# A change to a kernel

A Trainium2 kernel in raw Bass. Each change is traced through the code before it is run; then its result is given, and at the end why.

## The inputs

From the reference program:

~~~python
D_MODEL = 1024
BATCH = 1
SEQ = 256
DEPTH = 2
GRID_W = 64
CTX_LEN = 256
A_WIDTH = D_MODEL // 4
A_GROUPS = 4
A_GDIM = A_WIDTH // A_GROUPS
CHUNK = 128
B_HEAD_DIM = 64
B_HEADS = (D_MODEL // 2) // B_HEAD_DIM
B_KV_HEADS = B_HEADS // 4
B_WIDTH = B_HEADS * B_HEAD_DIM
WINDOW = 128
BLOCK = 128
C_V_DIM = 64
C_QK_DIM = C_V_DIM // 2
C_HEADS = (D_MODEL // 4) // C_V_DIM
C_WIDTH = C_HEADS * C_V_DIM
Q_BLOCK = 128
MIX_WIDTH = A_WIDTH + B_WIDTH + C_WIDTH
PROJ_SIZES = (2 * A_WIDTH, B_WIDTH, B_KV_HEADS * B_HEAD_DIM, B_KV_HEADS * B_HEAD_DIM,
              C_HEADS * 2 * C_QK_DIM, C_HEADS * 2 * C_QK_DIM, C_WIDTH)
PROJ_WIDTH = sum(PROJ_SIZES)
D_FF = 256 * ((8 * D_MODEL // 3 + 255) // 256)
CONV_W = 3
ROPE_BASE = 10000.0
EPS = 1e-6
N_MIXERS = 2
N_HEADS = 8
KV_HEADS = 2
GROUP = N_HEADS // KV_HEADS
HEAD_DIM = D_MODEL // N_HEADS
Q_DIM = N_HEADS * HEAD_DIM
KV_DIM = KV_HEADS * HEAD_DIM
AXIS_DIM = HEAD_DIM // 2
AXIS_PAIRS = AXIS_DIM // 2
D_FF_2 = 2816
def setup_inputs(seed=0):
    out = dict(first_inputs(seed))
    for name, value in second_inputs(seed + 1).items():
        if name != "x":
            out[name + "_2"] = value
    return out
def setup_inputs(seed=0):
    import zlib
    import numpy as np
    out = dict(_drawn_inputs(seed))
    spreads = {}
    factors = {'b_ada': 3.798,
     'norm1_g': 8.0,
     'norm2_g': 8.0,
     'a_bs': 8.0,
     'b_qnorm': 8.0,
     'b_knorm': 8.0,
     'b_sink': 8.0,
     'c_qnorm': 8.0,
     'c_knorm': 8.0,
     'c_lam': 8.0,
     'c_subln': 56.928,
     'conv_b': 8.0,
     'g_pre_mix_2': 3.428,
     'g_post_mix_2': 21.528,
     'g_post_ffn_2': 23.712,
     'g_q_2': 21.843,
     'g_k_2': 23.475,
     'b_pool_2': 64.0,
     'pool_scale_2': 29.264,
     'conv_b_2': 28.447,
     'b_mod_2': 3.312,
     'g_pre_ffn_2': 7.162}
    for name, (base, spread) in spreads.items():
        noise = np.random.default_rng([zlib.crc32(name.encode()), seed]).standard_normal(out[name].shape)
        drawn = base * np.exp(spread * noise) if base else spread * noise
        out[name] = __import__('jax').numpy.asarray(drawn.astype(out[name].dtype))
    for name, factor in factors.items():
        out[name] = (out[name] * factor).astype(out[name].dtype)
    return out
~~~

## The kernel

This version passes the check below. Parts that the changes do not touch are left out, as marked.

~~~python
import math
from contextlib import ExitStack
import numpy as np
import concourse.bass as bass
from concourse import mybir
F32, F32R, BF16 = mybir.dt.float32, mybir.dt.float32r, mybir.dt.bfloat16
ALU = mybir.AluOpType
ACT = mybir.ActivationFunctionType
AX = mybir.AxisListType
P = 128
D = 1024
KT = D // P
# ... lines 13 to 16 left out
NLAYER = 4
IS_L = [True, True, False, False]
TN = [512, 512, 512, 256]
TT = [512, 256, 256, 256]
LAM_INIT = [0.8 - 0.6 * math.exp(-0.3 * i) for i in range(2)]
NEG = -float(2 ** 100)
NPROJ = [16, 16, 12, 4]
# ... lines 24 to 27 left out
LAYER_BLOCKS = [NPROJ[l] + NOUT[l] + NUP + NDOWN for l in range(NLAYER)]
BASE = [sum(LAYER_BLOCKS[:l]) for l in range(NLAYER + 1)]
# ... lines 30 to 32 left out
TPROJ = [17, 16, 12, 8]
LAYER_TILES = [TPROJ[l] + NOUT[l] + NUP + KT for l in range(NLAYER)]
TBASE = [sum(LAYER_TILES[:l]) for l in range(NLAYER + 1)]
# ... lines 36 to 40 left out
L_QK = ["ck0", "ck1", "cq0", "cq1", "bk", "bq0", "bq1", "bq2", "bq3"]
S_PROJ = ["k0", "k1"] + [f"q{h}" for h in range(8)] + ["v0", "v1"]
S_QK = ["k0", "k1"] + [f"q{h}" for h in range(8)]
# ... lines 44 to 81 left out
def qk_kind(l, name):
    if IS_L[l]:
        kind = name[0]
# ... lines 85 to 87 left out
def stat_cols(l):
# ... lines 89 to 91 left out
    for n in names:
        kind, nh, nt, _ = qk_kind(l, n)
# ... lines 94 to 98 left out
def build(nc, A):
    ctx = ExitStack()
    with ctx:
# ... lines 102 to 125 left out
        NT = sb("NT", [P, 2, 512], at=yat + 4096)
# ... lines 127 to 164 left out
        VV = sb("VV", [P, 4, 384], at=w0 + 51200)
        AU = sb("AU", [P, 2, 512], at=w0 + 57344)
        AV = sb("AV", [P, 4, 256], at=w0 + 61440)
        OT = sb("OT", [P, 4, 768], at=w0 + 65536)
        TAB = sb("TAB", [P, 1536], at=w0 + 77824)
        WST = sb("WST", [P, 4, P], at=w0 + 83968)
        BS = sb("BS", [P, 2, P], at=w0 + 86016)
# ... lines 172 to 183 left out
        banks = [ctx.enter_context(nc.psum_tensor(f"B{i}", [P, 512], F32)) for i in range(8)]
        GB, MODP, STAT, RB = banks[4], banks[5], banks[6], banks[7]
        def sem(name):
            return ctx.enter_context(nc.semaphore(name))
# ... lines 188 to 190 left out
        hi_done, lo_done, blk_used, drained = sem("hi_done"), sem("lo_done"), sem("blk_used"), sem("drained")
# ... lines 192 to 204 left out
        qsq, qstat, qrs, qrr, qre, qrb, qnorm, qrot, qrope, chain = (
            sem("qsq"), sem("qstat"), sem("qrs"), sem("qrr"), sem("qre"), sem("qrb"), sem("qnorm"), sem("qrot"),
            sem("qrope"), sem("chain"))
        vn_ready, amix, amul, a_hi, bfc = sem("vn_ready"), sem("amix"), sem("amul"), sem("a_hi"), sem("bfc")
        qc_hi, qc_lo, av_rs = sem("qc_hi"), sem("qc_lo"), sem("av_rs")
        stacked = [sem(f"stacked{q}") for q in range(4)]
        sc_mm, nm_done, p_done, pd_done, pt_mm, pt_ev, pv_mm = (sem("sc_mm"), sem("nm_done"), sem("p_done"),
                                                                sem("pd_done"), sem("pt_mm"), sem("pt_ev"),
                                                                sem("pv_mm"))
# ... lines 214 to 255 left out
        qk_names = [L_QK, L_QK, S_QK]
        def items(l):
            out, grp = [], 0
            for qt in range(TT[l] // P):
                for h in range(8):
                    val = lambda kt, h=h: SV[:, kt, P * (h // 4):P * (h // 4) + P]
                    out.append(dict(h=h, qt=qt, keys=(0, 512), q=2 + h, k=h // 4, val=val, grp=grp, n=len(out),
                                    last=h % 4 == 3, first=h % 4 == 0))
# ... lines 264 to 268 left out
        def slots(l):
            out, nq = [], TT[l] // P
            for j in range(8 * nq):
                qt, h, kind = j // 8, j % 8 // 2, "cb"[j % 2]
                S = dict(j=j, kind=kind, qt=qt, h=h, keys=(0, 512) if qt < 2 else (256, 512), u=2 * j, first=h == 0,
                         last=h == 3, grp=2 * qt + (kind == "b"), n=[3 * (j // 2)])
# ... lines 275 to 289 left out
        OB = {"c": banks[6], "b": banks[7]}
# ... lines 291 to 296 left out
        def proj_tiles(l):
            names, out, b = proj_names[l], [], 0
            while b < len(names):
# ... lines 300 to 307 left out
                for q in range(0, nq, per):
                    out.append(dict(b=b, name=name, blocks=blocks, qs=list(range(q, q + per)), last=q + per == nq))
                b += blocks
            assert len(out) == TPROJ[l]
            return out
# ... lines 313 to 318 stand in the diff
            return [q if 0 <= q < nqk else None for q in (slot - 1, slot - (3 if IS_L[l] else 2))]
        def mixes(l):
            nq = TT[l] // P
            return ([("b", qt, banks[(0, 1, 4)[qt] if qt < nq - 1 else 5]) for qt in range(nq)]
                    + [("c", h, banks[6 + h]) for h in range(nq // 2)])
        STEPS = [None, None, {4 * j + 8: [j] for j in range(4)}]
        MIXES = [mixes(0), mixes(1)]
        NMIX = [len(MIXES[0]), len(MIXES[1]), 4]
        assert mt_base == [0, NMIX[0], NMIX[0] + NMIX[1]]
        def mix_out(l, j, T):
            kind, k, bank = MIXES[l][j]
# ... lines 330 to 332 left out
        OUT_BANKS = [[2, 3, 0, 1], [2, 3, 0, 1], [0, 1, 2, 3]]
# ... lines 334 to 404 left out
        def _(gp):
# ... lines 406 to 416 left out
            def tables(l):
                if l:
                    gp.wait_ge(blk_used, BASE[l])
# ... lines 420 to 440 left out
            def proj(l):
                for i in range(NSLOT[l]):
# ... lines 443 to 446 left out
                    root, _ = lagged(l, i)
# ... lines 448 to 500 left out
        def _(act):
            act_f = nc.scalar.activation
            def hi_split(n4, s, kts):
                act.wait_ge(raw_ready[s], 16 * n4 + 16)
                if not (isinstance(n4, int) and n4 == 0):
                    act.wait_ge(blk_used, 4 * n4 - 3 + s)
                act_f(WH[s][:, 0:kts, :], RAW[s][:, 0:kts, :], ACT.Copy).then_inc(hi_done, 1)
            def ahead(n):
                if n + 4 < BASE[NLAYER]:
                    hi_split((n + 4) // 4, (n + 4) % 4, block_kts(n + 4))
            def row_out(g):
# ... lines 512 to 519 left out
                act_f(ROW[:], GB[:], ACT.Copy).then_inc(gb_ev, 1)
            def first_squares(kt):
# ... lines 522 to 525 left out
                act_f(SQ[:, kt % 2, :] if kt else ACC[:], X[:, kt, :], ACT.Square).then_inc(acc_sq, 1)
            def late_squares(key, c):
                l, which = key
                r = ROUND[key]
                if which[0] == "p":
                    act.wait_ge(drained, TBASE[l] + 2 * c + 2)
# ... lines 532 to 536 left out
                act_f(SQ[:, c % 2, :].rearrange("p (a b) -> p a b", b=256), src, ACT.Square).then_inc(sq_ready, 2)
            def roots(key):
# ... lines 539 to 544 left out
                act_f(RS[:, 0:nt], STAT[:, 0:nt], ACT.Sqrt, scale=1.0 / D, bias=epsc).then_inc(rs_ready, 1)
# ... lines 546 to 575 left out
            def warm(func):
                act_f(WARM[:, warmed[0]:warmed[0] + 1], epsc, func)
                warmed[0] += 1
            def tile_squares(l, which, m, a, bank):
# ... lines 580 to 582 left out
                first = isinstance(m, int) and m == 0
# ... lines 584 to 586 left out
                if not IS_L[l]:
                    act_f(out, bank[:, 0:t], ACT.Square).then_inc(acc_sq, 1)
                    return
                act.wait_ge(drained, (TOUT0[l] if which == "out" else TDOWN0[l]) + m + 1)
                if isinstance(m, int):
                    act_f(out, X[:, m, 0:t], ACT.Square).then_inc(acc_sq, 1)
                else:
                    act_f(SQ[:, a:a + 1, 0:t], X[:, bass.ds(m, 1), 0:t], ACT.Square).then_inc(acc_sq, 1)
            warmed = [0]
            def proj(l):
# ... lines 597 to 599 left out
                for i in range(NSLOT[l]):
                    q = i - QS[l]
                    if IS_L[l] and 0 <= q - 4 < 4:
                        k, t = q - 4, proj_tokens(l, L_QK[q - 4])
                        act.wait_ge(qnorm, nq + k + 1)
                        for h in range(2 * (k % 2), 2 * (k % 2) + 2):
                            act_f((SCKH if k < 2 else SCQ)[:, h, 0:t], QC[k][:, 0:t], ACT.Copy).then_inc(qc_hi, 1)
                    if IS_L[l] and q == 2:
# ... lines 608 to 616 stand in the diff
                        else:
                            part += 1
                            act.wait_ge(tile_mm, part)
                        if name in qk_names[l]:
                            if nq + q >= 2:
                                act.wait_ge(qstat, nq + q - 1)
                            act_f(SQ[:, q % 2, 0:t], bank[:, 0:t], ACT.Square).then_inc(qsq, 1)
                            act_f(qk_tile(l, q)[:, 0:t], bank[:, 0:t], ACT.Copy, scale=vec(l, qk_kind(l, name)[3])
                                  ).then_inc(drained, 1)
                        elif name[:2] == "au":
                            act_f(AU[:, int(name[2]), 0:t], bank[:, 0:t], ACT.Gelu_apprx_tanh).then_inc(drained, 1)
                        else:
                            to = {"bv": VV, "av0": AV, "v0": SV}[name]
                            nqs, w = len(T["qs"]), P * T["blocks"]
                            act_f(to[:, T["qs"][0]:T["qs"][0] + nqs, :],
                                  bank[:, 0:nqs * w].rearrange("p (a b) -> p a b", b=w),
                                  ACT.Gelu_apprx_tanh if name == "av0" else ACT.Copy).then_inc(drained, 1)
                    root, _ = lagged(l, i)
                    if root is not None:
                        name = qk_names[l][root]
                        kind, nh, nt, _ = qk_kind(l, name)
                        c, w = col[name], nh * nt
# ... lines 639 to 645 stand in the diff
                        row_out({(0, 7): 1, (0, 15): 2, (1, 5): 5, (2, 8): 7}[l, i])
                    if IS_L[l] and i == 5:
                        act.wait_ge(tab_in[l], 48)
                        for k in range(3):
                            src = ident if k == 0 else TAB[:, LT[f"mask{k - 1}"]:LT[f"mask{k - 1}"] + P]
                            ins = act_f(BFC[:, k, :], src, ACT.Copy)
                        ins.then_inc(bfc, 1)
            def copy_pt(l, i, nk):
# ... lines 654 to 656 left out
                act_f(PTS[:, i % 2, 0:nk], banks[2 + i % 2][:, 0:nk], ACT.Copy).then_inc(pt_ev, 1)
            def weave(l):
                S, nq = SLOTS[l], TT[l] // P
                ub, ib = total(NUNIT, l), total(NITEM, l)
                def exps(s):
# ... lines 662 to 670 left out
                    if s["kind"] == "b" and s["last"]:
                        g = s["qt"]
                        act.wait_ge(sink_in, g + 1 + (4 if l else 0))
                        act_f(SM[:, 8 * g:8 * g + 8], SM[:, 8 * g:8 * g + 8], ACT.Exp).then_inc(sink_exp, 1)
                def gated_hi(b):
                    act.wait_ge(amul, 2 * l + b + 1)
                    act_f(HH[:, b, 0:TT[l]], AU[:, b, 0:TT[l]], ACT.Copy).then_inc(a_hi, 1)
# ... lines 678 to 681 left out
                def mix_hi(j):
                    out, src = mix_out(l, j, HH)
                    act.wait_ge(mt_mm, mt_base[l] + j + 1)
                    if MIXES[l][j][0] == "c":
                        ins = act_f(out, src, ACT.Copy, scale=LAM[:, l, 3:4])
                    else:
                        ins = act_f(out, src, ACT.Copy)
                    ins.then_inc(m_hi, 1)
                for j in range(len(S) + 2):
                    if j >= 2:
                        s = S[j - 2]
                        for i in s["n"]:
# ... lines 694 to 701 stand in the diff
                for j in range(nq - 1, NMIX[l]):
                    mix_hi(j)
            def attention(l):
                its = ITEMS[l]
                ub, ib = total(NUNIT, l), total(NITEM, l)
                def exps(it):
# ... lines 708 to 711 left out
                    act_f(PB[:, u % 4, :], SBANK[u % 3][:], ACT.Exp, bias=SM[:, 320 + u:321 + u], scale=-1.0,
                          accum_out=SM[:, 384 + u:385 + u]).then_inc(p_done, 1)
                def mix_hi(j):
                    qt, c, n, m = mix_groups(l)[j]
                    act.wait_ge(mt_mm, mt_base[l] + j + 1)
                    act_f(HH[:, m:m + n, P * qt:P * qt + P], banks[5][:].rearrange("p (a b) -> p a b", b=P),
                          ACT.Copy).then_inc(m_hi, 1)
                for j in range(len(its) + 8):
                    if 2 <= j < len(its) + 2:
# ... lines 721 to 726 stand in the diff
                for m in range(NOUT[l]):
                    n = OUT0[l] + m
                    bank = banks[OUT_BANKS[l][m % 4]]
                    if m == 6:
                        warm(ACT.Sqrt)
                    if not IS_L[l]:
                        act.wait_ge(blk_used, n + 1)
                        tile_squares(l, "out", m, m % 2, bank)
                        act_f(YB[:, m, :], bank[:, 0:256], ACT.Copy, scale=DER[:, 2, m, 0:1]).then_inc(drained, 1)
# ... lines 736 to 739 left out
            def w_up(l):
                t = TT[l]
                def body(i, last):
                    for j in range(2):
# ... lines 744 to 752 left out
                        act.wait_ge(blk_used, 4 * n4 + s0 + 1)
                        act_f(yg, banks[s0][:, 0:t], ACT.Identity, scale=g_w(1), bias=cbg).then_inc(affine, 1)
                        split(n4, s0, last)
                        act.wait_ge(drained, TUP0[l] + 4 * i + s0 + 1)
                        act_f(yg, yg, ACT.Silu).then_inc(silu_done, 1)
                        act.wait_ge(blk_used, 4 * n4 + s0 + 2)
                        if IS_L[l]:
# ... lines 760 to 763 left out
                            act_f(yv, banks[s0 + 1][:, 0:t], ACT.Identity, scale=v_w, bias=cbv).then_inc(affine, 1)
# ... lines 765 to 767 left out
                        else:
                            act.wait_ge(drained, TUP0[l] + 4 * i + s0 + 2)
                        mid = MIDH[t][:, pair, :] if isinstance(i, int) else MIDH[t][:, bass.ds(pair, 1), :]
                        act_f(mid, yv if isinstance(i, int) else Y[:, 2 * j + 1:2 * j + 2, 0:t], ACT.Copy).then_inc(
# ... lines 772 to 776 left out
            def w_down(l):
                def body(i, last):
                    if last:
                        warm(ACT.Sqrt)
                    for a in range(2):
                        for s in range(4):
                            n4 = DOWN0[l] // 4 + 2 * i + a
                            act.wait_ge(blk_used, 4 * n4 + s + 1)
                            if s == 3 and not IS_L[l]:
# ... lines 786 to 792 left out
                                act_f(yb, src, ACT.Copy, scale=gate).then_inc(drained, 1)
# ... lines 794 to 805 left out
            act_f(CV[:, 0:4 * KT], CV[:, 0:4 * KT], ACT.Silu).then_inc(cv_ready, 1)
            for l in range(2):
                act.wait_ge(lam_dots, l + 1)
                act_f(LAM[:, l, 0:2], LAM[:, l, 0:2], ACT.Exp).then_inc(lam_exp, 1)
# ... lines 810 to 814 left out
            for l in range(NLAYER):
# ... lines 816 to 823 left out
                else:
                    act.wait_ge(gw_used, unit_index(10, 3) + 1)
                    for g in range(4):
                        act.wait_ge(pooled, g + 1)
                        act_f(HH[:, 2 * g:2 * g + 2, 0:256], HG[:, 2 * g:2 * g + 2, :], ACT.Copy).then_inc(pool_hi, 1)
# ... lines 829 to 840 left out
        def _(dve):
            v = nc.vector
            links = [0]
            def link(ins):
                ins.then_inc(chain, 1)
                links[0] += 1
                dve.wait_ge(chain, links[0])
# ... lines 848 to 851 left out
            def ahead(n):
                if n + 4 < BASE[NLAYER]:
                    lo_split((n + 4) // 4, (n + 4) % 4, block_kts(n + 4))
            def mod_apply(g, second):
# ... lines 856 to 859 left out
                v.tensor_tensor(m, m, t, ALU.add).then_inc(mod_add, 1)
# ... lines 861 to 876 left out
            def norm(key):
# ... lines 878 to 886 left out
                if which[0] == "p":
# ... lines 888 to 901 left out
                    def add_back(c):
                        dve.wait_ge(post_t, base // 2 + c + 1)
                        x = X[:, 2 * c:2 * c + 2, 0:256]
                        v.tensor_tensor(x, x, NORM[256][:, 2 * (c % 2):2 * (c % 2) + 2, :], ALU.add).then_inc(resid, 2)
# ... lines 906 to 942 left out
            def proj(l):
# ... lines 944 to 946 left out
                def v_squares():
                    n = TT[l] // P
                    dve.wait_ge(drained, TBASE[l] + QS[l])
                    v.tensor_tensor(AVS[:, 0:n, :], AV[:, 0:n, :], AV[:, 0:n, :], ALU.mult).then_inc(av_sq, 1)
                    dve.wait_ge(av_sq, 2 * l + 1)
                    v.tensor_reduce(SM[:, 240:240 + 4 * n], AVS[:, 0:n, :].rearrange("p a (g c) -> p (a g) c", c=64),
                                    AX.X, ALU.add).then_inc(av_sq, 1)
                def v_means():
                    n = TT[l] // P
                    dve.wait_ge(av_rs, l + 1)
                    link(v.reciprocal(SM[:, 224:224 + 4 * n], SM[:, 104:104 + 4 * n]))
# ... lines 958 to 963 stand in the diff
                    dve.wait_ge(qrot, nq + q + 1)
                    x = qk_tile(l, q)[:, 0:256]
                    v.tensor_tensor(NT[:, q % 2, 0:256], banks[3][:, 0:256], TAB[:, tab[ss]:tab[ss] + 256], ALU.mult)
                    link(v.tensor_tensor(x, x, TAB[:, tab[cc]:tab[cc] + 256], ALU.mult))
                    v.tensor_tensor(x, x, NT[:, q % 2, 0:256], ALU.add).then_inc(qrope, 1)
                for i in range(NSLOT[l]):
                    root, norm_q = lagged(l, i)
                    k = i - QS[l] - 4
# ... lines 972 to 978 left out
                    if norm_q is not None:
                        nt = qk_kind(l, names[norm_q])[2]
                        dve.wait_ge(qrb, nq + norm_q + 1)
                        dve.wait_ge(qrope, nq + norm_q + 1)
                        x = qk_tile(l, norm_q)[:, 0:nt * P]
                        v.tensor_tensor(x, x, RB[:, 0:nt * P], ALU.mult).then_inc(qnorm, 1)
                    if root is not None:
                        if root == 0:
                            dve.wait_ge(tab_in[l], 48 if IS_L[l] else 16)
                        rope(root)
                    if root is not None:
                        _, nh, nt, _ = qk_kind(l, names[root])
                        c = col[names[root]]
                        dve.wait_ge(qrs, nq + root + 1)
# ... lines 993 to 999 stand in the diff
                        mod_apply({(0, 10): 1, (1, 4): 4, (1, 9): 5, (2, 11): 7}[l, i], l // 2)
            def weave(l):
                S, nq = SLOTS[l], TT[l] // P
                ub, ib, gbs = total(NUNIT, l), total(NITEM, l), total(NGROUP, l)
                def minima(s):
# ... lines 1005 to 1013 left out
                    if s["kind"] == "b":
# ... lines 1015 to 1017 left out
                        if s["last"]:
                            dve.wait_ge(nm_done, ub + s["u"] + 2)
                            g = s["qt"]
                            v.tensor_tensor(SM[:, 8 * g:8 * g + 8], SM[:, 314 + at:322 + at], vec(l, "sink", 0, 8),
                                            ALU.add).then_inc(sink_in, 1)
                def combine(s):
# ... lines 1024 to 1030 left out
                    v.scalar_tensor_tensor(out=PB[:, u % 4, 0:nk], in0=PB[:, (u + 1) % 4, 0:nk],
                                           scalar=SM[:, 465 + at:466 + at], in1=PB[:, u % 4, 0:nk], op0=ALU.mult,
                                           op1=ALU.add).then_inc(pd_done, 1)
                def group(s):
                    qt, bank = s["qt"], OB[s["kind"]]
                    dve.wait_ge(pv_mm, ib + s["n"][-1] + 1)
                    if s["kind"] == "b":
# ... lines 1038 to 1042 left out
                        v.tensor_tensor(OT[:, qt, 0:512].rearrange("p (h c) -> p h c", c=64),
                                        bank[:, 0:512].rearrange("p (h c) -> p h c", c=64),
                                        SM[:, 64 + 8 * k:72 + 8 * k].unsqueeze(2).broadcast_to((P, 8, 64)),
                                        ALU.mult).then_inc(group_out, 1)
                        return
                    u0 = s["at"] - 6
                    v.tensor_tensor(OT[:, qt, 512:768].rearrange("p (h c) -> p h c", c=64),
                                    bank[:, 0:256].rearrange("p (h c) -> p h c", c=64),
                                    SM[:, 464 + u0:472 + u0:2].unsqueeze(2).broadcast_to((P, 4, 64)),
                                    ALU.mult).then_inc(group_out, 1)
# ... lines 1053 to 1055 left out
                    link(v.tensor_tensor(NT[:, 0, 0:256], OT[:, qt, 512:768], OT[:, qt, 512:768], ALU.mult))
                    v.tensor_reduce(SM[:, 528 + 4 * qt:532 + 4 * qt],
                                    NT[:, 0, 0:256].rearrange("p (h c) -> p h c", c=64), AX.X,
                                    ALU.add).then_inc(c_sq, 1)
                def means():
                    dve.wait_ge(c_rs, l + 1)
                    link(v.reciprocal(SM[:, 560:560 + 4 * nq], SM[:, 544:544 + 4 * nq]))
                    for h in range(nq // 2):
                        o = OT[:, 2 * h:2 * h + 2, 512:768].rearrange("p a (h c) -> p a h c", c=64)
# ... lines 1065 to 1077 stand in the diff
                                    ALU.subtract).then_inc(a_lo, 1)
                def mix_lo(j):
                    out, src = mix_out(l, j, HL)
                    hi = mix_out(l, j, HH)[0].bitcast(F32)
                    dve.wait_ge(m_hi, mt_base[l] + j + 1)
                    if MIXES[l][j][0] == "c":
                        ins = v.scalar_tensor_tensor(out=out, in0=src, scalar=LAM[:, l, 3:4], in1=hi, op0=ALU.mult,
# ... lines 1085 to 1090 left out
                for j in range(len(S) + 4):
                    if j >= 4 and S[j - 4]["last"]:
                        group(S[j - 4])
                    if j < len(S):
# ... lines 1095 to 1104 stand in the diff
                        for k in range(nq - 1):
                            mix_lo(k)
                means()
                for k in range(nq - 1, NMIX[l]):
                    mix_lo(k)
            def attention(l):
# ... lines 1111 to 1116 left out
                def group(it):
# ... lines 1118 to 1121 left out
                    v.tensor_tensor(SOT[:, qt, c:c + 512].rearrange("p (h c) -> p h c", c=P),
                                    OBANK[g % 2][:, 0:512].rearrange("p (h c) -> p h c", c=P),
                                    SM[:, 464 + u0:468 + u0].unsqueeze(2).broadcast_to((P, 4, P)),
                                    ALU.mult).then_inc(group_out, 1)
                def mix_lo(j):
                    qt, c, n, m = mix_groups(l)[j]
                    dve.wait_ge(m_hi, mt_base[l] + j + 1)
                    v.tensor_tensor(HL[:, m:m + n, P * qt:P * qt + P], banks[5][:].rearrange("p (a b) -> p a b", b=P),
                                    HH[:, m:m + n, P * qt:P * qt + P].bitcast(F32), ALU.subtract).then_inc(m_lo, 1)
                for j in range(len(its) + 8):
                    if j < len(its):
                        minima(its[j])
                    if 4 <= j < len(its) + 4 and its[j - 4]["last"]:
# ... lines 1135 to 1140 stand in the diff
                for s in range(segs[TT[l]]):
                    cols = slice(256 * s, 256 * s + 256)
                    if isinstance(m, int):
                        x, g, y = X[:, m, cols], mod(l, part, m, s), bank[:, cols]
                    else:
                        x = X[:, bass.ds(m, 1), cols]
                        g = MOD[:, bass.ds(48 * l + 8 * part + m, 1), s:s + 1].rearrange("p a b -> p (a b)")
                        y = bank[:, cols].unsqueeze(1)
                    ins = v.scalar_tensor_tensor(out=x, in0=y, scalar=g, in1=x, op0=ALU.mult, op1=ALU.add)
                ins.then_inc(drained, 1)
            def accumulate(l, which, m, a):
# ... lines 1152 to 1155 left out
                v.tensor_tensor(ACC[:, 0:t], ACC[:, 0:t], SQ[:, a, 0:t], ALU.add).then_inc(acc_done, 1)
            def w_out(l):
                for m in range(NOUT[l]):
                    if IS_L[l]:
                        dve.wait_ge(blk_used, OUT0[l] + m + 1)
# ... lines 1161 to 1167 left out
            def w_up(l):
# ... lines 1169 to 1172 left out
                def body(i, last):
                    for j in range(2):
# ... lines 1175 to 1182 left out
                        def taps(which):
# ... lines 1184 to 1186 left out
                            v.scalar_tensor_tensor(out=y[:, :, 1:256], in0=b[:, :, 0:255], scalar=w(0, which),
                                                   in1=y[:, :, 1:256], op0=ALU.mult, op1=ALU.add).then_inc(tap0, 1)
                            dve.wait_ge(tap0, affine_base(l) + per * pair + which + 1)
                            v.scalar_tensor_tensor(out=y[:, :, 0:255], in0=b[:, :, 1:256], scalar=w(2, which),
                                                   in1=y[:, :, 0:255], op0=ALU.mult, op1=ALU.add).then_inc(drained, 1)
# ... lines 1192 to 1194 left out
                        if IS_L[l]:
                            taps(1)
                            dve.wait_ge(silu_done, pg + 1)
                            dve.wait_ge(drained, TUP0[l] + 4 * i + s0 + 2)
                            v.tensor_tensor(yv, yv, yg, ALU.mult).then_inc(prod, 1)
                        else:
                            dve.wait_ge(silu_done, pg + 1)
                            dve.wait_ge(blk_used, 4 * n4 + s0 + 2)
                            v.tensor_tensor(yv, banks[s0 + 1][:, 0:t], yg, ALU.mult).then_inc(drained, 1)
# ... lines 1204 to 1213 left out
            def weigh(n):
# ... lines 1215 to 1218 left out
                if n % 16 < 2:
                    v.tensor_scalar(acc, WINV[n % 6][:], c, None, ALU.mult).then_inc(weighed_v, 1)
                else:
                    dve.wait_ge(weighed_v, n - 1)
                    v.scalar_tensor_tensor(out=acc, in0=WINV[n % 6][:], scalar=c, in1=acc, op0=ALU.mult,
                                           op1=ALU.add).then_inc(weighed_v, 1)
            def w_down(l):
                def body(i, last):
                    for a in range(2):
                        for s in range(4):
                            n4 = DOWN0[l] // 4 + 2 * i + a
                            if s == 3 and IS_L[l]:
                                dve.wait_ge(blk_used, 4 * n4 + s + 1)
# ... lines 1232 to 1331 left out
        def _(pe):
            mm = nc.tensor.matmul
# ... lines 1334 to 1344 left out
            def products_tok(s, blocks, bank, qs):
                w = P * blocks
                for j, q in enumerate(qs):
                    cols = slice(P * q, P * q + P)
                    out = bank[:, w * j:w * j + w].rearrange("p (a b) -> p a b", b=P)
                    for k in range(8):
                        wh, wl = WHI[:, s:s + blocks, k, :], WLO[:, s:s + blocks, k, :]
                        mm(out, HH[:, k, cols], wh, start=k == 0, stop=False)
                        mm(out, HH[:, k, cols], wl, start=False, stop=False)
                        ins = mm(out, HL[:, k, cols], wh, start=False, stop=k == 7)
                return ins
# ... lines 1356 to 1420 left out
            def proj(l):
# ... lines 1422 to 1425 left out
                def sums(q):
                    kind, nh, nt, _ = qk_kind(l, names[q])
                    pe.wait_ge(qsq, nq + q + 1)
                    if nq + q:
                        pe.wait_ge(qrs, nq + q)
# ... lines 1431 to 1442 left out
                def rotate(q):
                    kind = qk_kind(l, names[q])[0]
                    c = {"b": LT["perm64"], "c": LT["perm32"], "s": ST["perm128"]}[kind]
                    pe.wait_ge(drained, TBASE[l] + QS[l] + q + 1)
                    if q:
# ... lines 1448 to 1458 stand in the diff
                            ins = products(n % 4, 8, bank, proj_tokens(l, T["name"]),
                                           ready=(nl_ready, base) if i == 0 else None)
                        else:
                            ins = products_tok(n % 4, T["blocks"], bank, T["qs"])
                        if T["last"]:
                            ins.then_inc(blk_used, T["blocks"])
                        else:
                            ins.then_inc(tile_mm, 1)
                    root, spr = lagged(l, i)
                    if root is not None:
                        sums(root)
                        if root == 0:
                            pe.wait_ge(tab_in[l], 48 if IS_L[l] else 16)
                        rotate(root)
                    if (l, i) in ((0, 9), (1, 3), (1, 8), (2, 10)):
                        mod_turn({(0, 9): 1, (1, 3): 4, (1, 8): 5, (2, 10): 7}[l, i])
                    if l == 0 and i < 16:
                        mod_unit(1 + i // 8, i % 8)
                    if l == 2 and i in (2, 4, 7):
# ... lines 1478 to 1483 stand in the diff
                if i >= 2:
                    pe.wait_ge(pt_ev, total(NITEM, l) + i - 1)
                for k in range(nk // P):
                    ins = nc.tensor.transpose(banks[2 + i % 2][:, P * k:P * k + P], PB[:, u % 4, P * k:P * k + P], ident)
                ins.then_inc(pt_mm, 1)
            def weave(l):
                S, nq = SLOTS[l], TT[l] // P
                ub, ib, gbs = total(NUNIT, l), total(NITEM, l), total(NGROUP, l)
                qb = total([9, 9, 10], l)
                def scores(s):
# ... lines 1494 to 1505 left out
                    for k, u in enumerate(us):
                        ins = mm(SB[u % 4][:, 0:b - a], QKB[64 * k:64 * k + 64, 1 + h, P * qt:P * qt + P],
# ... lines 1508 to 1510 left out
                    if qt < 2:
                        c = P * (1 - qt)
                        for u in us:
                            mm(SB[u % 4][:, c:c + P], BFC[:, 0, :], BFC[:, 1 + qt, :], start=False,
                               stop=True).then_inc(sc_mm, 1)
                def turns(s):
                    for k, i in enumerate(s["n"]):
                        if s["kind"] == "c":
                            pe.wait_ge(pd_done, total([16, 8], l) + s["j"] // 2 + 1)
                        else:
                            pe.wait_ge(p_done, ub + s["u"] + k + 1)
                        turn(l, i, s["u"] + k, s["keys"][1] - s["keys"][0])
                def values(s):
# ... lines 1524 to 1544 stand in the diff
                        pe.wait_ge(group_out, gbs + 2 * k + 2)
                        pe.wait_ge(p_done, ub + (len(S) - 1 if bank in (banks[0], banks[1]) else len(S)) * 2)
                        for a in range(4):
                            ins = nc.tensor.transpose(bank[:, P * a:P * a + P], OT[:, k, P * a:P * a + P], ident)
                    else:
                        pe.wait_ge(group_out, gbs + 2 * nq)
                        pe.wait_ge(ot_ready, total([2, 1], l) + k + 1)
                        for q in range(2):
                            for a in range(2):
                                c = 512 + P * a
# ... lines 1555 to 1572 stand in the diff
                        values(S[j - 3])
                    if 2 <= j < len(S) + 2:
                        turns(S[j - 2])
                    if j >= len(S) and j - len(S) < nq - 1:
# ... lines 1577 to 1590 left out
            def attention(l):
# ... lines 1592 to 1594 left out
                pe.wait_ge(drained, TBASE[l] + TPROJ[l])
                pe.wait_ge(qnorm, nq + len(qk_names[l]))
# ... lines 1597 to 1640 left out
            def w_out(l):
# ... lines 1642 to 1646 left out
                for m in range(8):
                    n = OUT0[l] + m
                    pe.wait_ge(lo_done, n + 1)
                    if m >= 4:
                        pe.wait_ge(drained, TOUT0[l] + m - 3)
                    products(n % 4, 8, banks[OUT_BANKS[l][m % 4]], TT[l], first=m >= len(begun),
                             ks=begun[m] if m < len(begun) else None).then_inc(blk_used, 1)
# ... lines 1654 to 1658 left out
            def w_up(l):
                t = TT[l]
                def body(i, last):
                    n4 = UP0[l] // 4 + i
                    for s in range(4):
                        pe.wait_ge(lo_done, 4 * n4 + s + 1)
                        pe.wait_ge(drained, TUP0[l] + 4 * i + s - 3)
                        products(s, 8, banks[s], t, ready=(nl_ready, nbase) if s == 0 else None).then_inc(blk_used, 1)
# ... lines 1667 to 1840 left out
~~~

## The check

Each version is built for the chip and then run in the instruction-level simulator with its race detector on. The run must end, and the outputs must be finite and agree with the reference within bounds. A version can fail by a data race, a semaphore race, a deadlock, NaN or inf, wrong values, a read of memory that it has not written, or a refusal by the build. The simulator fills memory that was never written with NaN and refuses most reads of bytes that still belong to an earlier tile.

## Change 1, to the kernel above

~~~diff
--- before.py
+++ after.py
@@ -313,6 +313,11 @@
         TILES = [proj_tiles(l) for l in range(3)]
         QS = [next(i for i, T in enumerate(TILES[l]) if T["name"] == qk_names[l][0]) for l in range(3)]
         NSLOT = [max(TPROJ[l], QS[l] + len(qk_names[l]) + 3) for l in range(3)]
+        def tile_bank(l, i):
+            if IS_L[l] and i >= TPROJ[l] - 2:
+                return banks[3 if i == TPROJ[l] - 2 else 2]
+            return banks[i % 3]
+        LATE_SPLITS = [{2 + 2 * b: BASE[l] + NPROJ[l] - n + b for b in range(n)} for l, n in enumerate((3, 3, 2))]
         PART0 = [sum(not T["last"] for m in range(l) for T in TILES[m]) for l in range(3)]
         def lagged(l, slot):
             nqk, slot = len(qk_names[l]), slot - QS[l]
@@ -608,9 +613,9 @@
                         act.wait_ge(av_sq, 2 * l + 2)
                         act_f(SM[:, 104:104 + TT[l] // 32], SM[:, 240:240 + TT[l] // 32], ACT.Sqrt, scale=1.0 / 64,
                               bias=epsc).then_inc(av_rs, 1)
-                    if i < TPROJ[l]:
+                    if i < TPROJ[l] - IS_L[l]:
                         T = TILES[l][i]
-                        name, n, bank = T["name"], BASE[l] + T["b"], banks[i % 3]
+                        name, n, bank = T["name"], BASE[l] + T["b"], tile_bank(l, i)
                         t = proj_tokens(l, name)
                         if T["last"]:
                             act.wait_ge(blk_used, n + T["blocks"])
@@ -639,7 +644,9 @@
                         act.wait_ge(qstat, nq + root + 1)
                         act_f(SM[:, c:c + w], STAT[:, c:c + w], ACT.Sqrt, scale=1.0 / {"b": 64, "c": 32, "s": P}[kind],
                               bias=epsc).then_inc(qrs, 1)
-                    if i < TPROJ[l] and TILES[l][i]["last"]:
+                        if root == len(qk_names[l]) - 1:
+                            warm(ACT.Exp)
+                    if i < TPROJ[l] - 1 and TILES[l][i]["last"]:
                         for b in range(TILES[l][i]["blocks"]):
                             ahead(BASE[l] + TILES[l][i]["b"] + b)
                     if (l, i) in ((0, 7), (0, 15), (1, 5), (2, 8)):
@@ -694,8 +701,13 @@
                             copy_pt(l, i, s["keys"][1] - s["keys"][0])
                     if j < len(S):
                         exps(S[j])
-                    if j in (3, 4):
-                        gated_hi(j - 3)
+                    if j == 1:
+                        act.wait_ge(blk_used, BASE[l] + NPROJ[l])
+                        act_f(VV[:, TN[l] // P - 1, :], tile_bank(l, TPROJ[l] - 1)[:, 0:384], ACT.Copy).then_inc(drained, 1)
+                    if j in LATE_SPLITS[l]:
+                        ahead(LATE_SPLITS[l][j])
+                    if j in (7, 8):
+                        gated_hi(j - 7)
                 for j in range(nq - 1):
                     mix_hi(j)
                 mean_roots()
@@ -721,6 +733,8 @@
                         copy_pt(l, its[j - 2]["n"], 512)
                     if j < len(its):
                         exps(its[j])
+                    if j in LATE_SPLITS[l]:
+                        ahead(LATE_SPLITS[l][j])
                     for k in STEPS[l].get(j - 1, []):
                         mix_hi(k)
             def w_out(l):
@@ -958,6 +972,14 @@
                     o = AV[:, 0:n, :].rearrange("p a (g c) -> p (a g) c", c=64)
                     v.tensor_tensor(o, o, SM[:, 224:224 + 4 * n].unsqueeze(2).broadcast_to((P, 4 * n, 64)),
                                     ALU.mult).then_inc(vn_ready, 1)
+                def gated(b):
+                    t = TT[l]
+                    dve.wait_ge(amix, 2 * l + b + 1)
+                    dve.wait_ge(qrope, nq + 9)
+                    link(v.tensor_tensor(NT[:, b, 0:t].rearrange("p (a c) -> p a c", c=P),
+                                         STAT[:, 0:t].rearrange("p (a c) -> p a c", c=P),
+                                         BS[:, b, :].unsqueeze(1).broadcast_to((P, t // P, P)), ALU.add))
+                    v.tensor_tensor(AU[:, b, 0:t], AU[:, b, 0:t], NT[:, b, 0:t], ALU.mult).then_inc(amul, 1)
                 def rope(q):
                     kind = qk_kind(l, names[q])[0]
                     tab, cc, ss = {"b": (LT, "c64", "s64"), "c": (LT, "c32", "s32"), "s": (ST, "c128", "s128")}[kind]
@@ -993,7 +1015,9 @@
                         v.reciprocal(SM[:, 120 + c:120 + c + nh * nt], SM[:, c:c + nh * nt]).then_inc(qrr, 1)
                     if IS_L[l] and i - QS[l] in (1, 3):
                         v_squares() if i - QS[l] == 1 else v_means()
-                    if i < TPROJ[l] and TILES[l][i]["last"]:
+                    if IS_L[l] and i - QS[l] in (10, 11):
+                        gated(i - QS[l] - 10)
+                    if i < TPROJ[l] - 1 and TILES[l][i]["last"]:
                         for b in range(TILES[l][i]["blocks"]):
                             ahead(BASE[l] + TILES[l][i]["b"] + b)
                     if (l, i) in ((0, 10), (1, 4), (1, 9), (2, 11)):
@@ -1065,13 +1089,6 @@
                         r = SM[:, 560 + 8 * h:568 + 8 * h].rearrange("p (a h) -> p a h", a=2)
                         v.tensor_tensor(o, o, r.unsqueeze(3).broadcast_to((P, 2, 4, 64)), ALU.mult).then_inc(
                             ot_ready, 1)
-                def gated(b):
-                    t = TT[l]
-                    dve.wait_ge(amix, 2 * l + b + 1)
-                    link(v.tensor_tensor(NT[:, b, 0:t].rearrange("p (a c) -> p a c", c=P),
-                                         banks[6 + b][:, 0:t].rearrange("p (a c) -> p a c", c=P),
-                                         BS[:, b, :].unsqueeze(1).broadcast_to((P, t // P, P)), ALU.add))
-                    v.tensor_tensor(AU[:, b, 0:t], AU[:, b, 0:t], NT[:, b, 0:t], ALU.mult).then_inc(amul, 1)
                 def gated_lo(b):
                     dve.wait_ge(a_hi, 2 * l + b + 1)
                     v.tensor_tensor(HL[:, b, 0:TT[l]], AU[:, b, 0:TT[l]], HH[:, b, 0:TT[l]].bitcast(F32),
@@ -1095,10 +1112,10 @@
                         minima(S[j])
                     if 1 <= j <= len(S) and S[j - 1]["kind"] == "c":
                         combine(S[j - 1])
-                    if j in (1, 2):
-                        gated(j - 1)
-                    if j in (4, 5):
-                        gated_lo(j - 4)
+                    if j - 1 in LATE_SPLITS[l]:
+                        ahead(LATE_SPLITS[l][j - 1])
+                    if j in (8, 9):
+                        gated_lo(j - 8)
                     if j == 6:
                         derive(l, 1)
                     if j == len(S) + 2:
@@ -1135,6 +1152,8 @@
                         group(its[j - 4])
                     if j == 6:
                         derive(l, 2)
+                    if j - 1 in LATE_SPLITS[l]:
+                        ahead(LATE_SPLITS[l][j - 1])
                     for k in STEPS[l].get(j - 1, []):
                         mix_lo(k)
             def residual(l, part, m, bank):
@@ -1448,11 +1467,25 @@
                         pe.wait_ge(qrope, nq + q)
                     mm(banks[3][:, 0:256], TAB[:, c:c + P], qk_tile(l, q)[:, 0:256], start=True,
                        stop=True).then_inc(qrot, 1)
+                def gated_mix(b):
+                    if b:
+                        pe.wait_ge(amul, 2 * l + 1)
+                    else:
+                        pe.wait_ge(vn_ready, l + 1)
+                        pe.wait_ge(qrs, nq + 9)
+                    for t in range(TT[l] // P):
+                        for e in range(2):
+                            g = 2 * b + e
+                            ins = mm(STAT[64 * e:64 * e + 64, P * t:P * t + P], AV[:, t, 64 * g:64 * g + 64],
+                                     WST[:, g, :], start=True, stop=True)
+                    ins.then_inc(amix, 1)
                 for i in range(NSLOT[l]):
-                    if i < TPROJ[l]:
+                    if i < TPROJ[l] - IS_L[l]:
                         T = TILES[l][i]
-                        n, bank = BASE[l] + T["b"], banks[i % 3]
+                        n, bank = BASE[l] + T["b"], tile_bank(l, i)
                         pe.wait_ge(lo_done, n + T["blocks"])
+                        if IS_L[l] and i == TPROJ[l] - 2:
+                            pe.wait_ge(qrope, nq + 9)
                         if i >= 3:
                             pe.wait_ge(drained, TBASE[l] + i - 2)
                         if T["qs"] is None:
@@ -1478,6 +1511,8 @@
                         mod_unit(7, {2: 5, 4: 6, 7: 7}[i])
                     if spr is not None:
                         spread(spr)
+                    if IS_L[l] and i - QS[l] in (10, 11):
+                        gated_mix(i - QS[l] - 10)
                 if l == 0:
                     mod_turn(2)
             def turn(l, i, u, nk):
@@ -1524,21 +1559,19 @@
                     a, b = s["keys"]
                     if s["first"] and s["qt"]:
                         pe.wait_ge(group_out, gbs + s["grp"] - 1)
-                    elif s["first"]:
-                        pe.wait_ge(amul, 2 * l + 1 + (s["kind"] == "b"))
+                    elif s["first"] and s["kind"] == "c":
+                        pe.wait_ge(amul, 2 * l + 2)
+                        pe.wait_ge(drained, TBASE[l] + TPROJ[l])
                     for c, vals, i in zip(s["cols"], s["vals"], s["n"]):
                         pe.wait_ge(pt_ev, ib + i + 1)
                         for k in range((b - a) // P):
                             ins = mm(OB[s["kind"]][:, c:c + 64], PTS[:, i % 2, P * k:P * k + P], vals[a // P + k],
                                      start=k == 0, stop=k == (b - a) // P - 1)
                         ins.then_inc(pv_mm, 1)
-                def gated_mix(b):
-                    for t in range(nq):
-                        for e in range(2):
-                            g = 2 * b + e
-                            ins = mm(banks[6 + b][64 * e:64 * e + 64, P * t:P * t + P], AV[:, t, 64 * g:64 * g + 64],
-                                     WST[:, g, :], start=True, stop=True)
-                    ins.then_inc(amix, 1)
+                def last_tile():
+                    T = TILES[l][-1]
+                    pe.wait_ge(drained, TBASE[l] + TPROJ[l] - 2)
+                    products_tok((BASE[l] + T["b"]) % 4, 3, tile_bank(l, TPROJ[l] - 1), T["qs"]).then_inc(blk_used, 3)
                 def mix(j):
                     kind, k, bank = MIXES[l][j]
                     if kind == "b":
@@ -1555,18 +1588,16 @@
                                 ins = nc.tensor.transpose(bank[:, 256 * a + P * q:256 * a + P * q + P],
                                                           OT[:, 2 * k + q, c:c + P], ident)
                     ins.then_inc(mt_mm, 1)
-                pe.wait_ge(vn_ready, l + 1)
-                pe.wait_ge(qrs, qb + 9)
-                gated_mix(0)
-                pe.wait_ge(drained, TBASE[l] + TPROJ[l])
+                pe.wait_ge(drained, TBASE[l] + 14)
                 for q in range(4):
                     pe.wait_ge(stacked[q], (128 if q < 2 else 64) * (l + 1))
                 for j in range(len(S) + 3):
                     if j == 1:
                         pe.wait_ge(qnorm, qb + 9)
-                        gated_mix(1)
                         pe.wait_ge(bfc, l + 1)
                         pe.wait_ge(mod_add, (3, 6)[l])
+                    if j == 2:
+                        last_tile()
                     if j < len(S):
                         scores(S[j])
                     if j >= 3:
~~~

### Trace

1. Hunks in order.
 - h1: `tile_bank` (bank 3 for tile TPROJ-2, bank 2 for TPROJ-1 in L layers) and `LATE_SPLITS`.
 - h2, h3: ACT `proj` stops one tile early for L layers, warms Exp after the last root, and postpones the last splits.
 - h4: ACT `weave` drains the last V tile at j=1, does late splits, and runs `gated_hi` at j=7,8.
 - h5: ACT `attention` late splits.
 - h6, h7: DVE `gated` moves to `proj` slots QS+10 and QS+11, reading STAT (bank 6) and writing NT, AU, `amul`.
 - h8, h9, h10: old `gated` removed, late splits on DVE, `gated_lo` at j=8,9.
 - h11, h12: PE `gated_mix` moves to `proj` into STAT, and the `proj` tile loop is shortened.
 - h13: PE `values` waits changed, `last_tile` added.
 - h14: PE `weave` preamble waits reduced, `last_tile()` called at j=2.

2. Tile numbers. `v_squares` waits TBASE+QS drains, so the AV and AU tiles precede the q/k tiles. That gives QS=4 for l=0 (2 AV, 2 AU, 9 q/k, 4 bv = 17) and QS=3 for l=1 (16 tiles). Both match `TPROJ`. The bv tile has 3 blocks, width 384, one q each, so the last tile goes to `VV[:, 3, :]`, which is what h4 writes with `TN[l] // P - 1`. Blocks 13 to 15 are late: `{2: 13, 4: 14, 6: 15}` plus BASE. For l=2 the last two blocks, 10 and 11, are late. No split is lost or repeated.

3. Does tile 15 (l=0) clash in bank 3 with `rotate`? The new `wait_ge(qrope, nq + 9)` comes after DVE has read bank 3 for the ninth rope. l=1 does the same at tile 14. Closed.

4. The moved `gated_mix(0)` writes STAT at slot 14 (l=0). Is the last statistic still being read? `wait_ge(qrs, nq + 9)` follows ACT's ninth root, STAT's reader. `gated_mix(1)` overwrites the same bank and waits `amul` 2l+1, which DVE raises only after its linked read of STAT. The slots exist: NSLOT is 17 and 16, and the slots used are 14, 15 and 13, 14. WST and BS fall under the 48 of `tab_in`, which PE and DVE wait for at root 0.

5. NT in `gated`: `NT[:, b, 0:512]` is also rope's scratch, last read by rope(8). `dve.wait_ge(qrope, nq + 9)` covers it, and `link` orders the add before the product. All operands are 4-byte and one comes from PSUM, which is legal. The operand forms are those of the removed block.

6. Is there a circular wait? DVE slot QS+10 first normalises q=7, which needs spread(7). PE issues that in the same slot before `gated_mix(0)`. DVE then waits `amix`, already issued. PE slot QS+11 waits `amul` 2l+1, from DVE's previous slot. In the weave, ACT at j=1 waits blk_used BASE+16; PE reaches `last_tile` at j=2 without needing anything ACT issues after that wait, by the printed waits. No cycle.

7. Removed waits in the `weave` preamble. The full drain wait becomes TBASE+14. The mix code pairs `banks[0], banks[1]` with the earlier `p_done` value, so the score banks appear to be 0, 1, 4, 5. In l=0, tiles 12 and 13 use banks 0 and 1 and lie within 14 drains. l=1 has the same indices, and its tile 14 is in bank 3. The scores are safe. The first c `values` waits amul 2l+2, covering bank 6. The b side (bank 7) lost its amul wait, but RB's reader is behind `qnorm`, waited for at j=1.

8. HH and HL are still inputs of `last_tile`. `gated_hi` comes at j=7, after ACT's own blk_used wait at j=1, and `gated_lo` follows `a_hi`. Safe. VV's readers: the first c `values` at j=3 waits drained TBASE+TPROJ, before any use.

9. Bank 2 around `last_tile`, first trip l=0. `tile_bank(0, 16)` is bank 2. Before writing, it waits drained TBASE+15, so tile 14 (bank 2) is out. For l=1 it waits 14, and bank 2's previous tile was 11. The write is safe. What touches bank 2 next?

10. PE at j=2 runs `last_tile()`, `scores(S[2])`, then `turns(S[0])`. S[0] has kind c and `n=[3*(j//2)]`=[0]. `turn(l, 0, ...)` transposes into `banks[2 + i % 2]` = bank 2, columns from 0. Its only wait inside is `if i >= 2`, so none for i=0. The wait in `turns` is pd_done ≥ 0+0+1.

11. Does pd_done=1 imply that ACT has read bank 2? It comes from `combine(S[0])` in DVE trip j=1, on S[0]'s exponentials. ACT order is exps(S[0]) at j=0, exps(S[1]) at j=1, then the blk_used wait, then `act_f(VV[:, 3, :], tile_bank(...)[:, 0:384], ACT.Copy).then_inc(drained, 1)`. Every `p_done` for S[0] is issued before the drain, so pd_done can stand at 1 before `last_tile` has even finished. It orders nothing against the drain.

12. Could `scores(S[2])` order it? Its opening lines are left out. It reuses the banks of units 0 and 1, which needs p_done ub+2. Even S[1]'s p_done precedes the drain, and the first `p_done` after the drain is S[2]'s own, which depends on these scores. The full drained wait stands in `values`, first run at j=3, one trip after the transpose. The old preamble's `wait_ge(drained, TBASE[l] + TPROJ[l])` had covered this and is gone.

13. Result: PE writes bank 2 columns 0 to 511 while ACT may be reading, or not yet have read, columns 0 to 383 of all 128 partitions. The Trainium skill's PSUM page says TensorE against ScalarE in one bank and quadrant is a collision, not arbitrated. The data hazard is also real: the last 128 tokens' V would be overwritten by transposed probabilities. The same occurs in l=1, item 0 again in bank 2.

14. Bank 3 compared: turn(1) comes at j=3, after `values(S[0])` waited for all drains, so it is ordered. Only item 0 is exposed.

15. Weighing: the moved gating closes with printed waits. The bank 2 transpose at j=2 has no printed wait leading from the VV drain, and no earlier fault was found. The forecast is a data race on bank 2; wrong V values would come only behind it.

Verdict before the run: it fails with a data race (chance of passing: 8 in 100).

### Result

The version failed with a data race.

~~~text
PsumBankConflict: PSUM bank conflict (core 0): Activation READ(B2) and the earlier PE WRITE(B2) both use PSUM bank 2, partitions 0-31, and nothing orders them: the earlier instruction is PE instruction #685 and engine Activation is only synchronized with PE instructions through #677.
Prior Instruction I-7681 :  PE Matmult out=[dt.float32@B2_set+384:[[512, 128], [1, 128]]] in=[dt.float32@CST_66_set:[[209, 128], [1, 128]], dt.float32@PB_120_set+384:[[2048, 128], [1, 128]]] start_tensor_calc=True stop_tensor_calc=True is_transpose=True tile_size=(128, 128) tile_position=(0, 0)  update:S[pt_mm]++1
Current Instruction I-1294 : ACT Activation wait:S[blk_used]>=16 out=[dt.float32@VV_122_set+1152:[[1536, 128], [1, 384]]] in=[dt.float32@B2_set:[[512, 128], [1, 384]], 0, 1, 0] func=ActivationFunctionType.Copy  update:S[drained]++1
~~~

## Trying a fix

Steps 10 to 13 found it: `blk_used` 16 is layer 0's `last_tile`, #685 item 0's last transpose into B2. PE needs `drained` TBASE+TPROJ before the `turns` of j=2. Bank 3 stays behind `values`; the preamble would deadlock, since the tile is issued later.

~~~diff
--- before.py
+++ after.py
@@ -1603,4 +1603,6 @@
                     if j >= 3:
                         values(S[j - 3])
+                    if j == 2:
+                        pe.wait_ge(drained, TBASE[l] + TPROJ[l])
                     if 2 <= j < len(S) + 2:
                         turns(S[j - 2])
~~~

The wait holds item 0's transposes until ACT has copied the last V tile, in both L layers. No cycle appears: at j=1 ACT needs scores and `last_tile`, both issued by PE before the wait, and DVE's `minima` for S[0] and S[1]. `values` keeps its own wait. The remaining risk is a second fault in left-out lines, such as a scratch or count clash of the moved gating or late splits. Chance of passing: 85 in 100.

The patched version passed the check.

The run confirms that this one wait clears the race in the simulator and that no second fault shows there; the patched version was not run on a chip. The patch cures the fault. It gives up the overlap of the drain with item 0's transposes and with what PE issues behind them, such as `scores(S[3])`, which stood before the wait in `values`. The same wait could stand at the head of `turns` for S[0]. The wait in `values` now repeats it. The remark on bank 3 rests, like step 14, on left-out item numbers.

## Why change 1 failed

The rule that decides the case is in the message and on the PSUM page of the Trainium skill: two engines must not touch one bank and quadrant unordered. The page reports an unarbitrated collision with wrong data, so the results on a chip could be wrong too (not run). Before the change the last V tile was issued in `proj`, and the `weave` preamble waited for all `TPROJ[l]` drains before any score or transpose.

The trace in hindsight. The forecast was right. Steps 10 to 12 decided it and hold. The recounts hold: 17 and 16 tiles, QS 4 and 3, slots 14/15 and 13/14, 15 and 14 drains before `last_tile`. Step 7 inferred the score banks from `mix`, step 12 rested on the left-out opening of `scores`, and step 14 on item numbers left out for kind b. The message settles step 12's doubt for layer 0, since nothing orders the pair. The pass of the patched version settles the other moved pieces for the simulator. Step 13's layer 1 claim follows from the same code; no separate message shows it. No second fault was named, and none showed.

To carry over. When the drain of a PSUM bank moves later and a full drain wait is removed, find the next access by another engine to that bank and quadrant, read or write. Check that something orders it after the drain: its own wait, an earlier wait on its engine, or a chain of waits through other engines. A semaphore raised by work issued before the drain does not do so.
